# A change to a kernel

A Trainium2 kernel in raw Bass. Each change is traced through the code before it is run; then its result is given, and at the end why.

## The inputs

From the reference program:

~~~python
D_MODEL = 1024
BATCH = 1
SEQ = 512
DEPTH = 2
GRID_W = 64
CTX_LEN = 256
MIX_WIDTH = D_MODEL
F_GROUPS = 4
F_CH = MIX_WIDTH // 2 // F_GROUPS
F_WIDTH = F_GROUPS * F_CH
H_DIFF = 4
DH = MIX_WIDTH // 2 // H_DIFF // 2
DV = 2 * DH
QK_WIDTH = H_DIFF * 2 * DH
ATT_WIDTH = H_DIFF * DV
F0 = 0
Q0 = F0 + F_WIDTH
K0 = Q0 + QK_WIDTH
V0 = K0 + QK_WIDTH
G0 = V0 + ATT_WIDTH
EVEN_IN = G0 + MIX_WIDTH
CONV_WIDTH = MIX_WIDTH
CONV_K = 3
ODD_IN = 4 * CONV_WIDTH
N_EVEN = (DEPTH + 1) // 2
N_ODD = DEPTH // 2
ROPE_BASE = 10000.0
Q_BLOCK = 128
EPS = 1e-6
ATTN_SCALE = DH ** -0.5
HEAD_DIM = 64
A_HEADS = 8
A_KV = 2
B_HEADS = 8
B_KV = 2
C_HEADS = 16
D_FF = 2816
WINDOW = 128
NA_KH = 8
NA_KW = 16
ROPE_THETA = 10000.0
EVEN_IN_2 = (A_HEADS + 2 * A_KV + B_HEADS + 2 * B_KV) * HEAD_DIM
EVEN_OUT = (A_HEADS + B_HEADS) * HEAD_DIM
ODD_IN_2 = 3 * C_HEADS * HEAD_DIM
ODD_OUT = C_HEADS * HEAD_DIM
NEG_INF = -1e30
_drawn_inputs = setup_inputs
def setup_inputs(seed=0):
    out = dict(first_inputs(seed))
    for name, value in second_inputs(seed + 1).items():
        if name != "x":
            out[name + "_2"] = value
    return out
def setup_inputs(seed=0):
    import zlib
    import numpy as np
    out = dict(_drawn_inputs(seed))
    spreads = {}
    factors = {'even_q_norm': 8.0,
     'even_k_norm': 8.0,
     'even_lambda_q1': 8.0,
     'even_subln': 6.927,
     'mix_norm_2': 2.692,
     'a_q_norm_2': 8.0,
     'a_k_norm_2': 8.0,
     'b_sink_2': 64.0,
     'c_rel_bias_2': 7.107}
    for name, (base, spread) in spreads.items():
        noise = np.random.default_rng([zlib.crc32(name.encode()), seed]).standard_normal(out[name].shape)
        drawn = base * np.exp(spread * noise) if base else spread * noise
        out[name] = __import__('jax').numpy.asarray(drawn.astype(out[name].dtype))
    for name, factor in factors.items():
        out[name] = (out[name] * factor).astype(out[name].dtype)
    return out
~~~

## The kernel

This version passes the check below. Parts that the changes do not touch are left out, as marked.

~~~python
import math
from contextlib import ExitStack
import concourse.bass as bass
from concourse import mybir
import numpy as np
P = 128
F32 = mybir.dt.float32
F32R = mybir.dt.float32r
ALU = mybir.AluOpType
ACT = mybir.ActivationFunctionType
AX = mybir.AxisListType
D = 1024
TOK = 512
CTX = 256
KEYS = TOK + CTX
DH = 64
# ... lines 17 to 21 left out
KT = D // P
JT = DFF // P
GW = 8 * P
RAW = 4
SPLIT = 2
# ... lines 27 to 34 left out
RAW0, SPL0 = {}, {}
# ... lines 36 to 66 left out
def chunks_of(j):
    return [k for k in (j - 1, j, j + 1) if 0 <= k < 4]
BAND = [(j, k) for j in range(4) for k in chunks_of(j)]
def build(nc, wstream, vecs, lams, xt, ctxt, cmat, rope, dft, wmask, nmask, nbias, out):
    with ExitStack() as ctx:
        def sb(name, shape, dt=F32):
            return ctx.enter_context(nc.sbuf_tensor(name, shape, dt))
        def sem(name):
            return ctx.enter_context(nc.semaphore(name))
        raw = sb("raw", [P, RAW, GW])
        w_hi = sb("w_hi", [P, SPLIT, GW], F32R)
        w_lo = sb("w_lo", [P, SPLIT, GW], F32R)
# ... lines 79 to 83 left out
        tb = sb("tb", [P, 8, TOK])
        nb = sb("nb", [P, 5, TOK])
        par = sb("par", [P, 120])
        tiny = sb("tiny", [P, 64])
        still = sb("still", [P, 4])
        c_win = sb("c_win", [P, KT, 40])
        pb = ctx.enter_context(nc.psum_tensor("pb", [P, 8, 512], F32))
        ident, ones, bones, rot_axial, rot_1d = (mat[:, i, :] for i in range(5))
# ... lines 92 to 95 left out
        def vcol(name, i=0):
            return vec[:, VEC[name] + i:VEC[name] + i + 1]
# ... lines 98 to 107 left out
        H = [area(4096 * s, KT, TOK) for s in range(2)]
# ... lines 109 to 115 left out
        Y2 = [area(22528 + 4096 * s, KT, TOK) for s in range(2)]
# ... lines 117 to 120 left out
        O_P = [tb[:, :, :].rearrange("p a b -> p (a b)")[:, 3 * P * i:3 * P * (i + 1)] for i in range(10)]
        def bias_buffer(hp):
            if hp % 2:
                return nb[:, 0:2, :].rearrange("p a b -> p (a b)")[:, 0:6 * P]
            return rt[:, 2:4, :].rearrange("p a b -> p (a b)")[:, 2 * P:8 * P]
        def pbuf(u):
            return tb[:, 3 * (u % 2):3 * (u % 2) + 3, :].rearrange("p a b -> p (a b)")
        fold = tiny[:, 56:64]
        C_WIN = tb[:, 3, 0:KT * 14].rearrange("p (k c) -> p k c", k=KT)
        S_BANKS = ((0, 1), (4, 5))
# ... lines 131 to 142 stand in the diff
        s_ada = sem("ada_groups_multiplied")
        s_ev = sem("banks_evacuated")
        s_ld = {n: sem("loaded_" + n) for n in ("vec", "mat", "x", "ctx", "rope", "dft", "dftc", "x2", "wmask", "lams",
                                                 "nmask")}
        s_nb = [sem(f"loaded_bias{b}") for b in range(2)]
        s_dve = sem("dve_chain")
        s_csil = sem("c_silu")
        s_par = sem("params_ready")
        s_dft_hi, s_dft_lo = sem("dft_hi"), sem("dft_lo")
        s_fu_hi = sem("fourier_u_hi")
        s_f1, s_f2 = sem("fourier_step1"), sem("fourier_step2")
        s_fab_hi, s_fab_lo = sem("fourier_ab_hi"), sem("fourier_ab_lo")
        s_fo = sem("fourier_out")
        s_qsq, s_qss, s_qrot = sem("qk_square"), sem("qk_sums"), sem("qk_rotated")
        s_qrs, s_qm, s_qhi, s_qlo = sem("qk_rstd"), sem("qk_done"), sem("qk_hi"), sem("qk_lo")
        s_qcx = sem("k_ctx_evacuated")
        s_qgain = sem("qk_gained")
        s_vhi, s_vlo, s_vt = sem("v_hi"), sem("v_lo"), sem("v_turned")
        s_row = sem("modulation_rows")
        s_turned = sem("modulation_turned")
        s_czero = sem("c_windows_zeroed")
        s_cwin = sem("c_window_written")
        s_fold = sem("fold_matrix_written")
        s_zero = sem("band_corners_zeroed")
# ... lines 167 to 173 stand in the diff
        NORMS = ["n0", "n0c", "n1", "n2", "n3", "n4", "n5", "n6", "n7", "n8"]
        ns = {n: sem(f"norm_{n}") for n in ("sq", "acc", "ss", "ln", "rs", "t", "hi", "lo")}
        s_out = sem("stored")
        TILE0, tiles = {}, 0
        for name, n in [("gate_in", 8), ("fourier", 4), ("k", 4), ("q", 4), ("v", 4), ("even_out", 8),
                        ("odd_in", 32), ("odd_out", 8), ("ffn0", 52), ("even2", 12), ("even2_out", 8),
                        ("ffn1", 52), ("ffn2", 52), ("odd2_v", 8), ("odd2_qk", 16), ("odd2_out", 8),
                        ("ffn3", 52)]:
            TILE0[name] = tiles
            tiles += n
        FFN_X = {"ffn0": "n2", "ffn1": "n4", "ffn2": "n5", "ffn3": "n7"}
        FFN_NEXT = {"ffn0": "n3", "ffn1": "n5", "ffn2": "n6", "ffn3": "n8"}
        FFN_NUM = {"ffn0": 0, "ffn1": 1, "ffn2": 2, "ffn3": 3}
# ... lines 187 to 203 left out
        def _(sp):
            def free(seg, back, t=0):
                if seg.startswith("ada"):
                    base = 0 if seg == "ada0" else COUNT["ada0"]
                    sp.wait_ge(s_ada, t * RAW + (base + back + 1))
                else:
                    sp.wait_ge(s_split, t * RAW + (SPL0[seg] + back + 1))
            def load(g, j):
                src = wstream[g] if isinstance(g, int) else wstream[bass.ds(g, 1)].rearrange("o p c -> p (o c)")
                sp.dma_start(raw[:, j, :], src).then_inc(s_raw[j], 16)
            for n, (seg, groups) in enumerate(SEGMENTS):
# ... lines 215 to 220 left out
                if seg == "even2":
                    for i in range(RAW, groups):
                        free(seg, i - RAW)
                        load(RAW0[seg] + order[i], i % RAW)
                elif groups > RAW:
                    with sp.Fori(1, groups // RAW) as t:
                        for j in range(RAW):
                            free(seg, j - RAW, t)
                            load(t * RAW + (RAW0[seg] + j), j)
        @block.gpsimd
        def _(pool):
            pool.memset(still[:, :], 0.0).then_inc(s_still, 1)
            pool.wait_ge(s_still, 1)
            def split(g, n, t=0, guard=True):
                j = n % RAW
                pool.wait_ge(s_raw[j], t * 16 + 16 * (g // RAW + 1))
                if guard:
                    pool.wait_ge(s_group, t * RAW + (n - SPLIT + 1))
                pool.tensor_tensor(still[:, 0:1], still[:, 1:2], still[:, 2:3], ALU.add)
                pool.tensor_scalar(w_hi[:, n % SPLIT, :], raw[:, j, :], 1.0, 1.0, ALU.mult, ALU.mult)\
                    .then_inc(s_hi, 1)
                pool.wait_ge(s_hi, t * RAW + (n + 1))
# ... lines 243 to 248 stand in the diff
                n, first, at_mask = P * len(cs), (cs[0] - j + 1) * P, BAND.index((j, cs[0])) * P
                if j == 0:
                    pool.wait_ge(s_nb[hp % 2], 16 * (hp // 2 + 1))
                if w >= 5:
                    pool.wait_ge(ct["t"], 2 * (w - 5) + 2)
                for side in range(2):
                    b0 = 3 * P * side + first
                    pool.tensor_tensor(O_P[2 * (w % 5) + side][:, 0:n], bias_buffer(hp)[:, b0:b0 + n],
                                       masks[:, at_mask:at_mask + n], ALU.add).then_inc(ct["bm"], 1)
            for seg, groups in SEGMENTS:
                if seg.startswith("ada"):
                    continue
                g0, n0 = RAW0[seg], SPL0[seg]
                if seg == "even_out":
                    for u in range(16):
                        p = pbuf(u)[:, 0:KEYS]
                        pool.wait_ge(at["r"], u + 1)
                        pool.tensor_scalar(p, p, tiny[:, 24 + 2 * (u % 2):25 + 2 * (u % 2)], 1.0, ALU.mult, ALU.mult)\
                            .then_inc(at["p0"], 1)
                    for i in range(groups):
                        split(g0 + i, n0 + i)
                    continue
                if seg == "even2":
                    for i in range(groups):
                        split(g0 + i, n0 + i)
                        if 2 <= i < 6:
                            half = E_VP[(i - 2) // 2][i % 2]
                            pool.memset(half.rearrange("p s k c -> p (s k c)").bitcast(F32), 0.0).then_inc(s_zero, 1)
                    continue
# ... lines 278 to 289 stand in the diff
                        split(g0 + i, n0 + i)
                    continue
                if seg == "odd2_qk":
                    pool.wait_ge(s_ld["nmask"], 16)
                    pool.wait_ge(ns["lo"], norm0("n6", "lo") + KT)
                    for i in range(3):
                        split(g0 + i, n0 + i)
                    for w in range(32):
                        bias_mask(w)
                        i = 3 if w == 0 else (w + 7) // 2
                        if (w == 0 or w % 2 == 1) and i < groups:
                            split(g0 + i, n0 + i)
                    continue
                for j in range(RAW):
                    split(g0 + j, n0 + j, guard=n0 + j >= SPLIT)
                if groups > RAW:
                    with pool.Fori(1, groups // RAW) as t:
                        for j in range(RAW):
                            split(g0 + j, n0 + j, t)
        @block.tensor
        def _(pe):
            def arrived(n, t=0):
                pe.wait_ge(s_split, t + (n + 1))
# ... lines 313 to 315 left out
            def group(bank, n, rhs, ready=None, t=0, kn=KT, k0=0, first=True, last=True,
                      middle=None):
                arrived(n, t)
                for k in range(kn):
                    if middle and k == kn // 2:
                        middle()
                    if ready:
                        ready(k0 + k)
                    for i, (a, b) in enumerate(PASSES):
                        mm = pe.matmul(pb[:, bank, :], W[a][:, n % SPLIT, k * P:(k + 1) * P], rhs(b, k0 + k),
                                       start=(first and k == 0 and i == 0),
                                       stop=(last and k == kn - 1 and i == 2))
                mm.then_inc(s_group, 1)
            def two_groups(tile_no, n, rhs, ready):
# ... lines 330 to 334 left out
                for i, k in steps:
# ... lines 336 to 339 left out
                    if k == KT - 1:
                        mm.then_inc(s_group, 1)
# ... lines 342 to 347 left out
            for i in range(COUNT["ada0"]):
# ... lines 349 to 353 left out
                pe.wait_ge(s_raw[i % RAW], 16 * (i // RAW + 1))
# ... lines 355 to 365 left out
            def ada_pair(u):
                for i in (2 * u, 2 * u + 1):
                    g = RAW0["ada1"] + i
                    pe.wait_ge(s_raw[g % RAW], 16 * (g // RAW + 1))
# ... lines 370 to 496 left out
            def values_a(p, part):
                h, t0 = p // 2, 2 * (p % 2) * P
                if part == 0:
                    pe.wait_ge(at["lo"], 4 * p + 4)
# ... lines 501 to 508 left out
            def out_sums_a(h):
                pe.wait_ge(at["osq"], h + 1)
                pe.wait_ge(at["lo"], min(8 * h + 13, 32))
                pe.matmul(pb[:, 2, :], ones, nb[:, 1, :], start=True, stop=True).then_inc(at["oss"], 1)
            def even_out_half(m, k0):
# ... lines 514 to 519 left out
                if k0:
                    mm.then_inc(s_group, 1)
            pe.wait_ge(s_vlo, 2)
            pe.wait_ge(s_qlo, 12)
            for u in range(21):
# ... lines 525 to 537 left out
                if u >= 8 and u % 4 == 0:
                    if u == 20:
# ... lines 540 to 545 left out
                        pe.wait_ge(at["ylo"], 4)
# ... lines 547 to 549 left out
            for k in range(4, KT):
                pe.wait_ge(at["ylo"], k + 1)
# ... lines 552 to 568 left out
            for m in range(8):
                bank_free(TILE0["odd_out"] + m)
                group(m % 4, SPL0["odd_out"] + m, lambda b, k: YO[b][:, k, :],
                      (lambda k: pe.wait_ge(ht["ylo"], k + 1)) if m == 0 else None)
            def ffn(name):
                n0, t0, norm, i = SPL0[name], TILE0[name], FFN_X[name], FFN_NUM[name]
# ... lines 575 to 582 left out
                with pe.Fori(0, 2) as t:
                    for m in range(4):
                        bank_free(t0 + 44 + m, t * 4)
                        for c in range(3):
                            pe.wait_ge(ft["alo"], JT * i + min(8 * c + 8, JT))
                            group(m, n0 + 44 + 3 * m + c, lambda b, k: A_FFN[b][:, k, :], None, t * 12,
                                  kn=min(8, JT - 8 * c), k0=8 * c, first=(c == 0), last=(c == 2))
# ... lines 590 to 592 left out
            def even2_tile(m):
# ... lines 594 to 597 left out
                group(m % 4, SPL0["even2"] + m, lambda b, k: H[b][:, k, :], h_ready("n3") if m == 0 else None,
                      middle=extras)
            for m in range(11):
                even2_tile(m)
            def turn_v(i):
                pe.wait_ge(s_ev, TILE0["even2"] + 11 + i)
                for t in range(4):
                    mm = pe.transpose(pb[:, V_BANKS[i], t * P:(t + 1) * P], tb[:, 6 + i, t * P:(t + 1) * P], ident)
                mm.then_inc(s_vt, 1)
            def pair_b(w):
# ... lines 608 to 615 stand in the diff
                        rows = slice(64 * side, 64 * side + 64)
                        mm = pe.matmul(pb[:, S_BANKS[w % 2][side], 0:(hi - lo) * P],
                                       E_Q[g][a][rows, i, j * P:(j + 1) * P], E_K[g][b][rows, lo * P:hi * P],
                                       start=(q == 0), stop=(q == 2))
                        if q == 2:
                            mm.then_inc(bt["s"], 1)
            def turn_b(w):
                g, i, j = pair_b(w)
                for side in range(2):
                    n = 2 * w + side
# ... lines 626 to 634 stand in the diff
            def values_b(half, side):
# ... lines 636 to 643 stand in the diff
                        mm = pe.matmul(pb[:, 2, q0 * P:q1 * P], E_VP[g][a][:, side, k, :],
                                       E_PT[side][b][:, k, q0 * P:q1 * P],
                                       start=(side == 0 and c == 0 and q == 0),
                                       stop=(side == 1 and c == len(pieces) - 1 and q == 2))
                if side == 1:
# ... lines 649 to 655 stand in the diff
                    scores_b(w)
                if w == 0:
                    turn_v(0)
                if w == 1:
                    even2_tile(11)
                if w == 2:
# ... lines 662 to 677 stand in the diff
                pe.wait_ge(s_ev, TILE0["odd2_v"])
                for i in range(4):
                    n = SPL0["odd2_v"] + 4 * half + i
                    arrived(n)
                    for kk in range(2):
                        k = 2 * i + kk
                        if half == 0:
                            pe.wait_ge(ns["lo"], norm0("n6", "lo") + k + 1)
                        for t in range(4):
                            for q, (a, b) in enumerate(PASSES):
                                mm = pe.matmul(pb[:, 4 * half + t, :], H[a][:, k, t * P:(t + 1) * P],
                                               W[b][:, n % SPLIT, kk * TOK:(kk + 1) * TOK],
                                               start=(k == 0 and q == 0), stop=(k == KT - 1 and q == 2))
                    mm.then_inc(s_group, 1)
            def scores_c(w):
                hp, j = divmod(w, 4)
                if w >= 1:
                    pe.wait_ge(ct["mx"], w)
                pe.wait_ge(s_ev, TILE0["odd2_qk"] + 2 * hp + 2)
                lo, hi = chunks_of(j)[0], chunks_of(j)[-1] + 1
# ... lines 698 to 705 left out
            def turn_c(w):
                for side in range(2):
                    n = 2 * w + side
                    pe.wait_ge(ct["p"], n + 1)
                    if n >= 3:
                        pe.wait_ge(ct["lo"], n - 2)
# ... lines 712 to 716 left out
            def values_c(half, side):
                hp, which = divmod(half, 2)
                pe.wait_ge(ct["lo"], 4 * half + 2 + side + 1)
                if side == 0 and half >= 1:
                    pe.wait_ge(ct["ylo"], 2 * half)
# ... lines 722 to 728 left out
            def qk_piece(n):
# ... lines 730 to 737 left out
                if piece == 3:
                    mm.then_inc(s_group, 1)
# ... lines 740 to 752 left out
            for m in range(8):
                bank_free(TILE0["odd2_out"] + m)
                group(m % 4, SPL0["odd2_out"] + m, lambda b, k: O_VY[b][:, k, :],
                      (lambda k: pe.wait_ge(ct["ylo"], 4 * k + 4)) if m == 0 else None)
            ffn("ffn3")
        @block.scalar
        def _(act):
# ... lines 760 to 767 left out
            def norm_rstd(norm, bank=7, n=TOK, dst=rstd):
# ... lines 769 to 774 left out
                act.activation(dst[:, 0:n], sd[:, 0:n], ACT.Exp, scale=-0.5).then_inc(ns["rs"], 1)
            def norm_hi(norm, k, dst, t_in, shift=None):
                act.wait_ge(ns["t"], norm0(norm, "t") + k + 1)
                if shift is None:
                    act.activation(dst, t_in, ACT.Copy).then_inc(ns["hi"], 1)
                else:
                    act.activation(dst, t_in, ACT.Identity, bias=shift).then_inc(ns["hi"], 1)
# ... lines 782 to 857 left out
            for m in range(4):
                act.wait_ge(s_group, SPL0["q"] + m + 1)
                qk_square(8 + m, m % 4)
                qk_rest(8 + m, QA[0][:, m, :])
            for t in (4, 5, 0, 1, 2, 3):
                act.wait_ge(s_group, SPL0["v"] + 4)
                act.activation(VA[0][:, t, :], pb[:, t, :], ACT.Copy).then_inc(s_vhi, 1)
            act.wait_ge(s_lam, 2)
            act.activation(tiny[:, 4:6], tiny[:, 2:4], ACT.Exp).then_inc(s_lam, 1)
            for u in range(23):
                if u == 17:
                    act.wait_ge(s_ada, COUNT["ada0"] + COUNT["ada1"])
                    act.activation(tb[:, 7, :], pb[:, 0, :], ACT.Copy).then_inc(s_row, 1)
# ... lines 871 to 874 left out
                if u >= 9 and u % 4 == 1:
# ... lines 876 to 880 left out
                    act.activation(nb[:, 3, :], nb[:, 2, :], ACT.Exp, scale=-0.5).then_inc(at["ors"], 1)
                if u >= 10 and u % 4 == 2:
                    h = (u - 10) // 4
                    act.wait_ge(at["y"], h + 1)
                    act.activation(YA[0][:, 4 + h, :], nb[:, 4, :], ACT.Copy).then_inc(at["yhi"], 1)
                if 2 <= u < 18:
# ... lines 887 to 889 left out
                    for half in range(2):
                        act.wait_ge(at["t"], 2 * v + half + 1)
                        act.activation(PTA[v // 2 % 2][0][:, 3 * half:3 * half + 3, (v % 2) * P:(v % 2) * P + P],
                                       pb[:, 2 + half, 0:3 * P].rearrange("p (a b) -> p a b", a=3),
                                       ACT.Copy).then_inc(at["hi"], 1)
                if u < 16:
                    act.wait_ge(at["mx"], u + 1)
# ... lines 897 to 904 left out
                if 1 <= u < 5:
                    act.activation(YA[0][:, u - 1, :], x[:, u - 1, :], ACT.Copy).then_inc(at["yhi"], 1)
            act.wait_ge(at["ylo"], 8)
            act.dma_start(x[:, :, :], xt).then_inc(s_ld["x2"], 16)
            def next_norm(norm, m, evacuated):
                act.wait_ge(s_ev, evacuated)
                if norm in LATER:
# ... lines 912 to 914 left out
                    act.activation(tile(H[0], m), xtile(m), ACT.Copy, scale=scale).then_inc(ns["hi"], 1)
# ... lines 916 to 920 left out
            def hi_tiles(norm, shift=None, permute=False):
                for k in range(KT):
# ... lines 923 to 926 left out
                    if shift is None:
                        act.activation(dst, src, ACT.Copy).then_inc(ns["hi"], 1)
                    else:
                        act.activation(dst, src, ACT.Identity, bias=par[:, shift + k:shift + k + 1])\
                            .then_inc(ns["hi"], 1)
            tail("n1", TILE0["even_out"])
            hi_tiles("n1", 56)
            with act.Fori(0, 8) as t:
                act.wait_ge(s_group, t * 4 + (SPL0["odd_in"] + 4))
                act.activation(tb[:, 3, :], pb[:, 3, :], ACT.Silu).then_inc(ht["s"], 1)
                act.wait_ge(s_ev, t * 4 + (TILE0["odd_in"] + 4))
                act.activation(tile(YO[0], t), tb[:, 6, :], ACT.Copy).then_inc(ht["yhi"], 1)
# ... lines 939 to 957 left out
            for m in range(10):
                act.wait_ge(s_group, SPL0["even2"] + m + 1)
# ... lines 960 to 962 left out
                c += 1
            wm = nb[:, 1, 0:3 * P]
            act.dma_start(wm, wmask).then_inc(s_ld["wmask"], 16)
            def v_hi(i):
                act.wait_ge(s_vt, i + 1)
                act.wait_ge(s_zero, 2 * (i + 1))
                for side in range(2):
                    cols = slice(64 * side, 64 * side + 64)
# ... lines 971 to 983 stand in the diff
                        act.wait_ge(bt["o"], v // 2 - 1)
                    for side in range(2):
                        n = 2 * v + side
                        act.wait_ge(bt["t"], n + 1)
                        act.activation(E_PT[side][0][:, c0:c0 + cs, j * P:(j + 1) * P],
                                       pb[:, T_BANKS[n % 3], 0:cs * P].rearrange("p (a b) -> p a b", a=cs),
                                       ACT.Copy).then_inc(bt["hi"], 1)
                if w < 32:
# ... lines 992 to 1009 stand in the diff
            act.dma_start(rt[:, 0:3, :].rearrange("p a b -> p (a b)")[:, 0:1280], nmask)\
                .then_inc(s_ld["nmask"], 16)
            ffn("ffn1")
            ffn("ffn2")
            hi_tiles("n6", permute=True)
            for half in range(2):
                for t in range(4):
                    act.wait_ge(s_group, SPL0["odd2_v"] + 4 * half + 4)
                    act.activation(O_VY[0][:, 4 * half + 1:4 * half + 5, t * P:(t + 1) * P],
                                   pb[:, 4 * half + t, :].rearrange("p (a b) -> p a b", a=4), ACT.Copy)\
# ... lines 1020 to 1023 left out
            def qk_hi(m):
# ... lines 1025 to 1027 left out
                act.wait_ge(s_group, SPL0["odd2_qk"] + m + 1)
                act.activation(O_QK[i % 2][w][0], pb[:, m % 2, :], ACT.Copy, scale=SCALE if w == 0 else 1.0)\
# ... lines 1030 to 1034 left out
            for w in range(32 + 5):
                if w % 2 == 1 and (w + 3) // 2 < 16:
                    qk_hi((w + 3) // 2)
                if w >= 6 and w % 2 == 0:
# ... lines 1039 to 1041 left out
                    for side in range(2):
                        rows = slice(64 * side, 64 * side + 64)
                        act.activation(O_VY[0][rows, hp, 2 * P * which:2 * P * (which + 1)],
                                       pb[rows, 7, 2 * P * side:2 * P * (side + 1)], ACT.Copy).then_inc(ct["yhi"], 1)
                if 1 <= w < 33:
                    v = w - 1
                    act.wait_ge(ct["r"], v + 1)
                    for side in range(2):
                        p, col = O_P[2 * (v % 5) + side][:, 0:P * len(chunks_of(v % 4))], 40 + 2 * (v % 4) + side
                        act.activation(p, p, ACT.Copy, scale=tiny[:, col:col + 1]).then_inc(ct["p"], 1)
                if 2 <= w < 34:
                    v = w - 2
                    j = v % 4
                    c0, cs = chunks_of(j)[0], len(chunks_of(j))
                    if v % 2 == 0 and v >= 4:
                        act.wait_ge(ct["o"], 2 * (v // 2 - 1))
                    for side in range(2):
                        n = 2 * v + side
                        act.wait_ge(ct["t"], n + 1)
                        act.activation(O_PT[side][0][:, c0:c0 + cs, j * P:(j + 1) * P],
                                       pb[:, CT_BANKS[n % 3], 0:cs * P].rearrange("p (a b) -> p a b", a=cs),
                                       ACT.Copy).then_inc(ct["hi"], 1)
                if w < 32:
                    hp, j = divmod(w, 4)
                    act.wait_ge(ct["mx"], w + 1)
                    for side in range(2):
                        p, col = O_P[2 * (w % 5) + side][:, 0:P * len(chunks_of(j))], 2 * (w % 4) + side
                        act.activation(p, p, ACT.Exp, bias=tiny[:, 8 + col:9 + col],
                                       accum_out=tiny[:, 16 + col:17 + col]).then_inc(ct["e"], 1)
# ... lines 1071 to 1079 left out
        def _(dve):
            chain = [0]
            def link(ins):
                chain[0] += 1
                ins.then_inc(s_dve, 1)
                dve.wait_ge(s_dve, chain[0])
# ... lines 1086 to 1099 left out
            dve.wait_ge(ns["ss"], norm0("n0", "ss") + 1)
# ... lines 1101 to 1107 left out
            for which in range(2):
# ... lines 1109 to 1112 left out
                ins = dve.scalar_tensor_tensor(par[:, 16 + 8 * which:24 + 8 * which],
                                               par[:, 16 + 8 * which:24 + 8 * which], 1.0,
                                               vec[:, norm_g:norm_g + 8], ALU.add, ALU.mult)
            ins.then_inc(s_par, 1)
            dve.wait_ge(s_par, 1)
            def norm_now(norm, k, src, rs, scale, t_buf):
                if k >= 2:
                    dve.wait_ge(ns["lo"], norm0(norm, "lo") + k - 1)
                dve.scalar_tensor_tensor(t_buf, src, scale, rs, ALU.mult, ALU.mult).then_inc(ns["t"], 1)
# ... lines 1122 to 1125 left out
                    dve.tensor_tensor(dst_lo, t_buf, dst_hi, ALU.subtract).then_inc(ns["lo"], 1)
# ... lines 1127 to 1173 left out
            def qk_gain(c, bank):
# ... lines 1175 to 1178 left out
                ins = dve.tensor_scalar(tb[:, 0 if n == TOK else 5, 0:n], pb[:, bank, 0:n], scale, None, ALU.mult)
# ... lines 1180 to 1229 left out
            for u in range(23):
# ... lines 1231 to 1257 left out
                if 2 <= u < 18:
                    v = u - 2
                    for half in range(2):
                        cols = slice((v % 2) * P, (v % 2) * P + P)
# ... lines 1262 to 1285 left out
            def update(norm, m, bank, scale, permute=False):
# ... lines 1287 to 1289 left out
                dve.scalar_tensor_tensor(xm, src, scale, xm, ALU.mult, ALU.add).then_inc(s_ev, 1)
            def tail(norm, seg, groups_per_tile, group0, tile0, scale, permute=False, bank0=0):
                for m in range(8):
                    dve.wait_ge(s_group, group0 + groups_per_tile * (m + 1))
# ... lines 1294 to 1296 left out
                    if norm in LATER:
                        gain, i = LATER[norm]
                        dve.wait_ge(ns["hi"], norm0(norm, "hi") + m + 1)
                        dve.wait_ge(s_ev, tile0 + m + 1)
                        dve.scalar_tensor_tensor(H[1][:, m, :], x[:, m, :], vcol(gain, i + m),
                                                 H[0][:, m, :].bitcast(F32), ALU.mult, ALU.subtract)\
                            .then_inc(ns["lo"], 1)
                    norm_add(norm, m)
            def norm_tiles(norm, scale, shift=None, permute=False):
                dve.wait_ge(ns["rs"], norm0(norm, "rs") + 1)
                for k in range(KT + 1):
                    if k < KT:
                        norm_now(norm, k, x[:, k, :], rstd, scale(k), tb[:, k % 2, :])
                    if k >= 1:
                        q = k - 1
                        lo, hi, t_in = H[1][:, q, :], H[0][:, q, :].bitcast(F32), tb[:, q % 2, :]
                        if permute:
                            lo, hi, t_in = col_order(lo), col_order(hi), by_column(t_in)
# ... lines 1315 to 1322 left out
            with dve.Fori(0, 8) as t:
                def taps(w):
                    return vec[:, bass.ds(t + (VEC["conv_w"] + 8 * w), 1)]
                def linked(n, ins):
                    ins.then_inc(s_dve, 1)
                    dve.wait_ge(s_dve, t * LINKS + (chain0 + n))
                n0, t0 = SPL0["odd_in"], TILE0["odd_in"]
                dve.wait_ge(s_group, t * 4 + (n0 + 1))
                dve.tensor_copy(tb[:, 0, :], pb[:, 0, :]).then_inc(s_ev, 1)
                dve.wait_ge(s_group, t * 4 + (n0 + 2))
                dve.wait_ge(s_ev, t * 4 + (t0 + 1))
                dve.tensor_tensor(padded[:, 1:TOK + 1], tb[:, 0, :], pb[:, 1, :], ALU.mult).then_inc(s_ev, 1)
# ... lines 1335 to 1340 left out
                dve.wait_ge(s_group, t * 4 + (n0 + 3))
                dve.tensor_tensor(tb[:, 2, :], tb[:, 1, :], pb[:, 2, :], ALU.mult).then_inc(s_ev, 1)
                dve.wait_ge(ht["s"], t + 1)
                dve.wait_ge(s_ev, t * 4 + (t0 + 3))
                dve.tensor_tensor(tb[:, 6, :], tb[:, 2, :], tb[:, 3, :], ALU.mult).then_inc(s_ev, 1)
                dve.wait_ge(ht["yhi"], t + 1)
                dve.tensor_tensor(tile(YO[1], t), tb[:, 6, :], tile(YO[0], t).bitcast(F32), ALU.subtract)\
                    .then_inc(ht["ylo"], 1)
            chain[0] += 8 * LINKS
            tail("n2", "odd_out", 1, SPL0["odd_out"], TILE0["odd_out"], lambda m: par[:, 72 + m:73 + m])
            def ffn(name):
                n0, t0, i = SPL0[name], TILE0[name], FFN_NUM[name]
                dve.wait_ge(ns["rs"], norm0(FFN_X[name], "rs") + 1)
                with dve.Fori(0, JT // 2) as t:
                    for j in range(2):
                        dve.wait_ge(s_group, t * 4 + (n0 + 2 * j + 1))
                        dve.tensor_tensor(tb[:, j, :], pb[:, 2 * j, :], rstd, ALU.mult).then_inc(s_ev, 1)
                        dve.wait_ge(s_group, t * 4 + (n0 + 2 * j + 2))
                        dve.tensor_tensor(tb[:, 4 + j, :], pb[:, 2 * j + 1, :], rstd, ALU.mult).then_inc(s_ev, 1)
# ... lines 1360 to 1373 left out
            def v_copy(i):
                dve.wait_ge(s_group, SPL0["even2"] + 11 + i)
                dve.tensor_copy(tb[:, 6 + i, :], pb[:, 2 + i, :]).then_inc(s_ev, 1)
            c = 12
            for m in range(11):
                dve.wait_ge(s_group, SPL0["even2"] + m + 1)
# ... lines 1380 to 1385 left out
            def v_lo(i):
                dve.wait_ge(s_vhi, 6 + 2 * i + 2)
                for side in range(2):
                    cols = slice(64 * side, 64 * side + 64)
                    dve.tensor_tensor(E_VP[i][1][:, side, :, cols],
                                      pb[:, V_BANKS[i], :].rearrange("p (k c) -> p k c", k=4)[:, :, cols],
                                      E_VP[i][0][:, side, :, cols].bitcast(F32), ALU.subtract).then_inc(s_vlo, 1)
            wm = nb[:, 1, 0:3 * P]
            minus_sink = tiny[:, 48:56].rearrange("p (s i) -> p s i", s=2)
            link(dve.tensor_scalar(tiny[:, 48:56], vec[:, VEC["sink"]:VEC["sink"] + 8], -1.0, None, ALU.mult))
# ... lines 1396 to 1410 stand in the diff
                    dve.wait_ge(bt["s"], 2 * w + 2)
                    s0, s1 = S_BANKS[w % 2]
                    if g == 0:
                        dve.tensor_reduce(tiny[:, 8 + c:10 + c], pb[:, s0:s1 + 1, :], AX.X, ALU.max, negate=True)\
                            .then_inc(bt["mx"], 1)
                    else:
                        cs = chunks_of(j)
# ... lines 1418 to 1445 stand in the diff
                        n = 2 * v + side
                        dst = [E_PT[side][part][:, c0:c0 + cs, j * P:(j + 1) * P] for part in range(2)]
                        dve.wait_ge(bt["hi"], n + 1)
                        dve.tensor_tensor(dst[1], pb[:, T_BANKS[n % 3], 0:cs * P].rearrange("p (a b) -> p a b", a=cs),
                                          dst[0].bitcast(F32), ALU.subtract).then_inc(bt["lo"], 1)
            tail("n4", "even2_out", 1, SPL0["even2_out"], TILE0["even2_out"], lambda m: 1.0)
            ffn("ffn1")
            ffn("ffn2")
            norm_tiles("n6", lambda k: vcol("mix_g", 8 + k), permute=True)
            for half in range(2):
                for t in range(4):
                    dve.wait_ge(s_vhi, 10 + 4 * half + t + 1)
                    dst = [O_VY[s][:, 4 * half + 1:4 * half + 5, t * P:(t + 1) * P] for s in range(2)]
                    dve.tensor_tensor(dst[1], pb[:, 4 * half + t, :].rearrange("p (a b) -> p a b", a=4),
                                      dst[0].bitcast(F32), ALU.subtract).then_inc(s_ev, 1)
            def qk_lo(m):
                i, w = divmod(m, 2)
                dve.wait_ge(ct["qk_hi"], m + 1)
                dve.scalar_tensor_tensor(O_QK[i % 2][w][1], pb[:, m % 2, :], SCALE if w == 0 else 1.0,
                                         O_QK[i % 2][w][0].bitcast(F32), ALU.mult, ALU.subtract)\
# ... lines 1466 to 1468 left out
            for w in range(32 + 5):
                if w % 2 == 1 and (w + 3) // 2 < 16:
                    qk_lo((w + 3) // 2)
                if w >= 6 and w % 2 == 0:
                    half = (w - 6) // 2
                    hp, which = divmod(half, 2)
                    dve.wait_ge(ct["yhi"], 2 * half + 2)
                    for side in range(2):
                        rows, cols = slice(64 * side, 64 * side + 64), slice(2 * P * which, 2 * P * (which + 1))
                        dve.tensor_tensor(O_VY[1][rows, hp, cols], pb[rows, 7, 2 * P * side:2 * P * (side + 1)],
                                          O_VY[0][rows, hp, cols].bitcast(F32), ALU.subtract).then_inc(ct["ylo"], 1)
                if w < 32:
# ... lines 1481 to 1488 left out
                    dve.tensor_scalar(tiny[:, 8 + c:10 + c], tiny[:, b:b + 2], -1.0, None, ALU.mult)\
                        .then_inc(ct["mx"], 1)
                if 2 <= w < 34:
                    v = w - 2
                    j = v % 4
                    c0, cs = chunks_of(j)[0], len(chunks_of(j))
                    for side in range(2):
                        dst = [O_PT[side][part][:, c0:c0 + cs, j * P:(j + 1) * P] for part in range(2)]
                        n = 2 * v + side
                        dve.wait_ge(ct["hi"], n + 1)
                        dve.tensor_tensor(dst[1], pb[:, CT_BANKS[n % 3], 0:cs * P].rearrange("p (a b) -> p a b", a=cs),
                                          dst[0].bitcast(F32), ALU.subtract).then_inc(ct["lo"], 1)
                if w < 32:
                    c = 2 * (w % 4)
                    dve.wait_ge(ct["e"], 2 * w + 2)
                    dve.reciprocal(tiny[:, 40 + c:42 + c], tiny[:, 16 + c:18 + c]).then_inc(ct["r"], 1)
# ... lines 1505 to 1510 left out
def constants():
    f = np.float32
    ident, ones = np.eye(P, dtype=f), np.ones((P, P), f)
    head = np.kron(np.eye(2, dtype=f), np.ones((DH, DH), f))
# ... lines 1515 to 1524 left out
    half = DH // 2
# ... lines 1526 to 1547 left out
def kernel(**inputs):
# ... lines 1549 to 1590 left out
    def cols(v):
# ... lines 1592 to 1625 left out
~~~

## The check

Each version is built for the chip and then run in the instruction-level simulator with its race detector on. The run must end, and the outputs must be finite and agree with the reference within bounds. A version can fail by a data race, a semaphore race, a deadlock, NaN or inf, wrong values, a read of memory that it has not written, or a refusal by the build. The simulator fills memory that was never written with NaN and refuses most reads of bytes that still belong to an earlier tile.

## Change 1, to the kernel above

~~~diff
--- before.py
+++ after.py
@@ -131,12 +131,19 @@
         T_BANKS = (3, 6, 7)
         C_BANKS = (4, 5)
         CT_BANKS = (2, 3, 6)
-        P_ROWS = ((5, 3), (0, 1), (2, 4))
+        P_ROWS = ((5, 3), (0, 1), (2, 4), (6, 7))
+        SINK = 3 * P
+        def late(v):
+            return 2 if v < 14 else 3
+        def pair_late(w):
+            return [v for v in (w - 3, w - 2) if 0 <= v < 32 and v + late(v) == w]
+        def half_side(w):
+            return [s for s in (w - 5, w - 4) if 0 <= s < 32 and s + 2 + late(s) == w]
         V_BANKS = (2, 7)
         PASSES = ((0, 0), (0, 1), (1, 0))
         W = (w_hi, w_lo)
         s_raw = [sem(f"raw_loaded{i}") for i in range(RAW)]
-        s_hi = sem("w_hi_split")
+        s_hi, s_half = sem("w_hi_split"), sem("w_hi_half_split")
         s_still = sem("still_zero")
         s_split = sem("w_split")
         s_group = sem("groups_multiplied")
@@ -167,7 +174,7 @@
         s_lam = sem("lambda_exp")
         at = {n: sem("attn_" + n) for n in ("s", "mx", "e", "r", "p0", "p", "t", "hi", "lo", "o", "ob", "osq", "oss",
                                             "oln", "ors", "y", "yhi", "ylo")}
-        bt = {n: sem("attn2_" + n) for n in ("s", "mx", "e", "es", "r", "p", "t", "hi", "lo", "o", "yhi", "ylo")}
+        bt = {n: sem("attn2_" + n) for n in ("s", "mx", "e", "sink", "r", "p", "t", "hi", "lo", "o", "yhi", "ylo")}
         ct = {n: sem("attn3_" + n) for n in ("s", "mx", "e", "p", "t", "hi", "lo", "o", "yhi", "ylo", "qk_hi", "bm", "r")}
         ht = {n: sem("conv_" + n) for n in ("s", "yhi", "ylo")}
         ft = {n: sem("ffn_" + n) for n in ("s", "a", "ahi", "alo")}
@@ -243,6 +250,31 @@
                 pool.tensor_tensor(w_lo[:, n % SPLIT, :], raw[:, j, :], w_hi[:, n % SPLIT, :].bitcast(F32),
                                    ALU.subtract).then_inc(s_split, 1)
             masks = rt[:, 0:3, :].rearrange("p a b -> p (a b)")
+            def split_half(g, n, half):
+                j, cols = n % RAW, slice(half * TOK, (half + 1) * TOK)
+                pool.wait_ge(s_raw[j], 16 * (g // RAW + 1))
+                pool.wait_ge(s_group, n - SPLIT + 1)
+                pool.tensor_tensor(still[:, 0:1], still[:, 1:2], still[:, 2:3], ALU.add)
+                ins = pool.tensor_scalar(w_hi[:, n % SPLIT, cols], raw[:, j, cols], 1.0, 1.0, ALU.mult, ALU.mult)
+                if half == 0:
+                    ins.then_inc(s_half, 1)
+                    pool.wait_ge(s_half, 1)
+                else:
+                    ins.then_inc(s_hi, 1)
+                    pool.wait_ge(s_hi, n + 1)
+                ins = pool.tensor_tensor(w_lo[:, n % SPLIT, cols], raw[:, j, cols], w_hi[:, n % SPLIT, cols].bitcast(F32),
+                                         ALU.subtract)
+                if half == 1:
+                    ins.then_inc(s_split, 1)
+            def sinks(w):
+                if w >= 16 + 4:
+                    pool.wait_ge(bt["e"], 2 * (w - 4) + 2)
+                else:
+                    pool.wait_ge(bt["t"], 2 * (w - 4) + 2)
+                for side in range(2):
+                    h = 4 * side + (w % 16) // 4
+                    pool.tensor_tensor(tb[:, P_ROWS[w % 4][side], SINK:SINK + 1], vcol("sink", h), still[:, 1:2],
+                                       ALU.add).then_inc(bt["sink"], 1)
             def bias_mask(w):
                 hp, j = divmod(w, 4)
                 cs = chunks_of(j)
@@ -278,12 +310,14 @@
                 if seg == "even2_out":
                     split(g0, n0)
                     for w in range(32):
-                        if w == 30:
-                            split(g0 + 1, n0 + 1)
+                        if w in (5, 9):
+                            split_half(g0 + 1, n0 + 1, (w - 5) // 4)
                         n = TOK if w < 16 else P * len(chunks_of(w % 4))
+                        if 14 <= w < 30:
+                            sinks(w + 2)
                         pool.wait_ge(bt["r"], w + 1)
                         for side in range(2):
-                            p = tb[:, P_ROWS[w % 3][side], 0:n]
+                            p = tb[:, P_ROWS[w % 4][side], (0 if w < 16 else SINK - n):(n if w < 16 else SINK)]
                             pool.tensor_scalar(p, p, tiny[:, 40 + 2 * (w % 4) + side:41 + 2 * (w % 4) + side], 1.0,
                                                ALU.mult, ALU.mult).then_inc(bt["p"], 1)
                     for i in range(2, groups):
@@ -608,8 +642,10 @@
                 return w // 16, (w % 16) // 4, w % 4
             def scores_b(w):
                 g, i, j = pair_b(w)
-                if w >= 2:
+                if 2 <= w < 18:
                     pe.wait_ge(bt["e"], 2 * (w - 2) + 2)
+                elif w >= 18:
+                    pe.wait_ge(bt["mx"], w - 1)
                 lo, hi = (0, 4) if g == 0 else (chunks_of(j)[0], chunks_of(j)[-1] + 1)
                 for q, (a, b) in enumerate(PASSES):
                     for side in range(2):
@@ -626,9 +662,11 @@
                     pe.wait_ge(bt["p"], n + 1)
                     if n >= 3:
                         pe.wait_ge(bt["lo"], n - 2)
-                    for c in range(4 if g == 0 else len(chunks_of(j))):
+                    cs = 4 if g == 0 else len(chunks_of(j))
+                    off = 0 if g == 0 else SINK - cs * P
+                    for c in range(cs):
                         mm = pe.transpose(pb[:, T_BANKS[n % 3], c * P:(c + 1) * P],
-                                          tb[:, P_ROWS[w % 3][side], c * P:(c + 1) * P], ident)
+                                          tb[:, P_ROWS[w % 4][side], off + c * P:off + (c + 1) * P], ident)
                     mm.then_inc(bt["t"], 1)
             GLOBAL = [[(k, 2 * half, 2 * half + 2) for k in range(4)] for half in range(2)]
             BANDED = [[(1, 0, 2), (0, 0, 2), (2, 1, 2)], [(2, 2, 4), (3, 2, 4), (1, 2, 3)]]
@@ -636,8 +674,8 @@
                 head = half // 2
                 g = head // 4
                 pe.wait_ge(bt["lo"], 4 * half + 2 + side + 1)
-                if side == 0 and half % 2 == 0 and head >= 1:
-                    pe.wait_ge(bt["ylo"], head)
+                if side == 0 and half >= 2:
+                    pe.wait_ge(bt["ylo"], half - 1)
                 pieces = (BANDED if g else GLOBAL)[half % 2]
                 for c, (k, q0, q1) in enumerate(pieces):
                     for q, (a, b) in enumerate(PASSES):
@@ -649,7 +687,16 @@
                     mm.then_inc(bt["o"], 1)
             pe.wait_ge(s_ev, TILE0["even2"] + 10)
             pe.wait_ge(s_qlo, 17)
-            for w in range(32 + 4):
+            def out_piece(m, k0, k1):
+                arrived(SPL0["even2_out"] + m)
+                for k in range(k0, k1):
+                    pe.wait_ge(bt["ylo"], 2 * k + 2)
+                    for i, (a, b) in enumerate(PASSES):
+                        mm = pe.matmul(pb[:, m, :], W[a][:, (SPL0["even2_out"] + m) % SPLIT, k * P:(k + 1) * P],
+                                       Y2[b][:, k, :], start=(k == 0 and i == 0), stop=(k == KT - 1 and i == 2))
+                if k1 == KT:
+                    mm.then_inc(s_group, 1)
+            for w in range(32 + 5):
                 if w == 16:
                     pe.wait_ge(s_qlo, 22)
                 if w < 32:
@@ -662,16 +709,19 @@
                     turn_v(1)
                 if w == 3:
                     pe.wait_ge(s_vlo, 6)
-                if 2 <= w < 34:
-                    turn_b(w - 2)
-                if w >= 4:
-                    values_b((w - 4) // 2, w % 2)
-            for m in range(8):
+                for v in pair_late(w):
+                    turn_b(v)
+                for s in half_side(w):
+                    values_b(s // 2, s % 2)
+                if w == 34:
+                    pe.wait_ge(bt["mx"], 31)
+                    out_piece(0, 0, 6)
+            out_piece(1, 0, 6)
+            out_piece(0, 6, KT)
+            out_piece(1, 6, KT)
+            for m in range(2, 8):
                 bank_free(TILE0["even2_out"] + m)
-                if m == 2:
-                    pe.wait_ge(bt["ylo"], 8)
-                group(m % 4, SPL0["even2_out"] + m, lambda b, k: Y2[b][:, k, :],
-                      (lambda k: pe.wait_ge(bt["ylo"], k + 1)) if m == 0 else None)
+                group(m % 4, SPL0["even2_out"] + m, lambda b, k: Y2[b][:, k, :])
             ffn("ffn1")
             ffn("ffn2")
             for half in range(2):
@@ -971,13 +1021,14 @@
                     act.activation(E_VP[i][0][:, side, :, cols],
                                    pb[:, V_BANKS[i], :].rearrange("p (k c) -> p k c", k=4)[:, :, cols], ACT.Copy)\
                         .then_inc(s_vhi, 1)
-            for w in range(32 + 5):
-                if w >= 8 and w % 4 == 0:
-                    head = (w - 8) // 4
-                    act.wait_ge(bt["o"], 2 * head + 2)
-                    act.activation(Y2[0][:, head, :], pb[:, 2, :], ACT.Copy).then_inc(bt["yhi"], 1)
-                if 2 <= w < 34:
-                    v = w - 2
+            for w in range(32 + 6):
+                for s in half_side(w - 1):
+                    if s % 2 == 1:
+                        half = s // 2
+                        cols = slice(2 * P * (half % 2), 2 * P * (half % 2) + 2 * P)
+                        act.wait_ge(bt["o"], half + 1)
+                        act.activation(Y2[0][:, half // 2, cols], pb[:, 2, cols], ACT.Copy).then_inc(bt["yhi"], 1)
+                for v in pair_late(w):
                     j = v % 4
                     c0, cs = (0, 4) if v < 16 else (chunks_of(j)[0], len(chunks_of(j)))
                     if v % 2 == 0 and v >= 4:
@@ -992,18 +1043,18 @@
                     g, j = w // 16, w % 4
                     n = TOK if g == 0 else P * len(chunks_of(j))
                     act.wait_ge(bt["mx"], w + 1)
-                    if w >= 3:
-                        act.wait_ge(bt["t"], 2 * (w - 3) + 2)
+                    if w == 3:
+                        act.wait_ge(s_vt, 2)
+                    if g == 1:
+                        act.wait_ge(bt["sink"], 2 * (w - 16) + 2)
+                    elif w >= 4:
+                        act.wait_ge(bt["t"], 2 * (w - 4) + 2)
                     for side in range(2):
-                        p, col = tb[:, P_ROWS[w % 3][side], 0:n], 2 * (w % 4) + side
+                        p, col = tb[:, P_ROWS[w % 4][side], (0 if g == 0 else SINK - n):(n if g == 0 else SINK + 1)], \
+                            2 * (w % 4) + side
                         act.activation(p, pb[:, S_BANKS[w % 2][side], 0:n] if g == 0 else p, ACT.Exp,
                                        bias=tiny[:, 8 + col:9 + col], accum_out=tiny[:, 16 + col:17 + col])\
                             .then_inc(bt["e"], 1)
-                    if g == 1:
-                        for side in range(2):
-                            h, col = 4 * side + (w % 16) // 4, 2 * (w % 4) + side
-                            act.activation(tiny[:, 24 + col:25 + col], tiny[:, 8 + col:9 + col], ACT.Exp,
-                                           bias=vcol("sink", h)).then_inc(bt["es"], 1)
                 if w in (0, 2):
                     v_hi(w // 2)
             tail("n4", TILE0["even2_out"])
@@ -1396,15 +1447,9 @@
             def reciprocals(v):
                 c = 2 * (v % 4)
                 dve.wait_ge(bt["e"], 2 * v + 2)
-                total = tiny[:, 16 + c:18 + c]
-                if v >= 16:
-                    dve.wait_ge(bt["es"], 2 * (v - 16) + 2)
-                    b = 36 + 2 * (v % 2)
-                    link(dve.tensor_tensor(tiny[:, b:b + 2], total, tiny[:, 24 + c:26 + c], ALU.add))
-                    total = tiny[:, b:b + 2]
-                dve.reciprocal(tiny[:, 40 + c:42 + c], total).then_inc(bt["r"], 1)
-            for w in range(32 + 5):
-                if 1 <= w < 33 and w != 2:
+                dve.reciprocal(tiny[:, 40 + c:42 + c], tiny[:, 16 + c:18 + c]).then_inc(bt["r"], 1)
+            for w in range(32 + 6):
+                if 1 <= w < 17 and w != 2:
                     reciprocals(w - 1)
                 if w < 32:
                     g, i, j, c = w // 16, (w % 16) // 4, w % 4, 2 * (w % 4)
@@ -1418,28 +1463,31 @@
                         n, first = P * len(cs), (cs[0] - j + 1) * P
                         if w == 16:
                             dve.wait_ge(s_ld["wmask"], 16)
-                        dve.wait_ge(bt["t"], 2 * (w - 3) + 2)
+                        dve.wait_ge(bt["t"], 2 * (w - 4) + 2)
                         b = 32 + 2 * (w % 2)
                         for side in range(2):
-                            link(dve.tensor_tensor_reduce(tb[:, P_ROWS[w % 3][side], 0:n],
+                            link(dve.tensor_tensor_reduce(tb[:, P_ROWS[w % 4][side], SINK - n:SINK],
                                                           pb[:, S_BANKS[w % 2][side], 0:n], wm[:, first:first + n],
                                                           1.0, -3.0e38, ALU.add, ALU.max,
                                                           tiny[:, b + side:b + side + 1]))
                         dve.scalar_tensor_tensor(tiny[:, 8 + c:10 + c], tiny[:, b:b + 2], -1.0, minus_sink[:, :, i],
                                                  ALU.mult, ALU.min).then_inc(bt["mx"], 1)
+                if 17 <= w < 33:
+                    reciprocals(w - 1)
                 if w == 1:
                     v_lo(0)
                     reciprocals(1)
                     v_copy(1)
                 if w == 3:
                     v_lo(1)
-                if w >= 8 and w % 4 == 0:
-                    head = (w - 8) // 4
-                    dve.wait_ge(bt["yhi"], head + 1)
-                    dve.tensor_tensor(Y2[1][:, head, :], pb[:, 2, :], Y2[0][:, head, :].bitcast(F32),
-                                      ALU.subtract).then_inc(bt["ylo"], 1)
-                if 2 <= w < 34:
-                    v = w - 2
+                for s in half_side(w - 1):
+                    if s % 2 == 1:
+                        half = s // 2
+                        cols = slice(2 * P * (half % 2), 2 * P * (half % 2) + 2 * P)
+                        dve.wait_ge(bt["yhi"], half + 1)
+                        dve.tensor_tensor(Y2[1][:, half // 2, cols], pb[:, 2, cols],
+                                          Y2[0][:, half // 2, cols].bitcast(F32), ALU.subtract).then_inc(bt["ylo"], 1)
+                for v in pair_late(w):
                     j = v % 4
                     c0, cs = (0, 4) if v < 16 else (chunks_of(j)[0], len(chunks_of(j)))
                     for side in range(2):
~~~

### Trace

1. Hunks in order.
- Constants: `P_ROWS` gains row pair (6, 7), so the period goes from 3 to 4. `SINK` = 384. `late`, `pair_late` and `half_side` schedule the turns and value sums. `s_half` is new.
- `bt`: "es" goes, "sink" comes.
- Pool helpers: `split_half` (w_hi, w_lo by halves) and `sinks` (column 384 of the P rows).
- Pool even2_out: split of group n0+1 moves from w=30 to w=5 and 9. `sinks(w+2)` runs for w=14..29. Banded P sits at 384-n..384.
- `scores_b`: from w=18 it waits on "mx" instead of "e".
- `turn_b`: new rows and offset.
- `values_b`: waits `ylo >= half-1` from half 2.
- PE loop: 37 steps, `out_piece` on banks 0 and 1.
- ACT: bank 2 evacuated per half, exp spans the sink column.
- DVE: reciprocal without the sink add, per-half `ylo`, shifted P.

2. Schedule by hand. `pair_late`: w=2 gives 0, w=15 gives 13, w=16 gives none, w=17 gives 14, w=34 gives 31. `half_side`: w=4 gives 0, w=17 gives 13, w=18 gives none, w=19 gives 14, w=36 gives 31. PE reaches 36 with `range(32 + 5)`. ACT and DVE use `half_side(w - 1)` up to w=37. Every turn and value sum occurs once, in order.

3. Rows 6 and 7 at w=3: do they still hold v? `v_copy` writes `tb[:, 6 + i, :]` and `turn_v` reads it. ACT has `if w == 3: act.wait_ge(s_vt, 2)`, and both turns are issued by PE step 2. Closed. For w=4..15, `bt["t"]` at 2(w-4)+2 covers the last reader of the same rows.

4. Sink column. For w=16..19, `sinks` waits for the transposes of w-4, which read all 512 columns. For w>=20, transposes stop at column 384, so waiting `bt["e"]` of w-4 covers the last user of column 384. ACT waits `bt["sink"]` at 2(w-16)+2 and `mx` at w+1 before reading 384-n..384 inclusive, all of it written. Head `4*side + (w % 16)//4` agrees with the "(s i)" layout of `minus_sink`. The accumulator therefore sums scores plus exp(sink-max), which is what the removed "es" add supplied.

5. Does Pool's wait in `sinks` deadlock? Pool w=14 runs sinks(16), waiting t>=26, the turn of 12, whose P was scaled at w=12. Pool w=17 runs sinks(19), waiting t>=32, the turn of 15 at PE step 18. That follows scores 18, which need mx>=17, that is DVE step 16. No wait there needs Pool step 17. Pool w=29 runs sinks(31), waiting e of 27, which needs sink 27, done at Pool step 25. Closed.

6. DVE order at w>=16: mx(w) waits t of w-4, turned at PE step w-1 (w>=18). That needs r of w-4, from DVE step w-3, and lo of w-5, made by DVE step w-2. Both come earlier. At w=17, the reciprocal of 16 follows mx(17), which needs scores 17 and so e>=32, ACT step 15. No cycle.

7. `split_half` with n = n0+1: `s_group >= n0` is met by tile 11 of even2 at PE step 1. `s_half` is used once, to 1. `s_hi` continues at n0+2 = n+1. The half-0 w_lo write carries no increment; is it covered by `s_split`? The Trainium skill states each Q7 core works through its instructions in order and an instruction completes only when all eight cores are done, so the later increment covers it. Both halves write separate columns, and each w_lo follows a wait on its own w_hi.

8. Score banks. From w=18, `mx >= w-1` says DVE has finished reading the pair of w-2; the banded exp reads SBUF. `out_piece(0, ...)` at w=34 waits mx>=31, so scores 30 in banks 0 and 1 are read. Its `ylo` wait up to 12 concerns halves 0..11, evacuated by DVE step 29. The two pieces use separate banks, so `start` in bank 1 leaves bank 0's bits alone. Bank 2 for m=2 follows `ylo >= 16`. Closed.

9. Bank 2 in `values_b`. Half 0 writes columns 0..255 and half 1 columns 256..511; the start flag of half 1 clears bits but not data, and half 0 is complete, so values hold. Are the new per-half reads ordered against the next half's writes? ACT reads `pb[:, 2, cols]` after `bt["o"] >= half+1`, DVE after `yhi`. PE starts a half under `pe.wait_ge(bt["ylo"], half - 1)`. For half 1 there is no ylo wait at all; for half 2 only ylo>=1, half 0's evacuation.

10. Look for another order, with half 1: PE issues values_b(1, 0) at step 6. Its other wait is lo>=7, from DVE step 5 (v=3). ACT's copy of half 0 comes from `half_side(5)`, which is s=1, at ACT step 6; DVE's subtraction is at DVE step 6. The remaining PE waits at step 6 are e of 4, p of 4 and lo of 3, all produced without ACT's or DVE's step-6 evacuation. So nothing orders PE's write of bank 2, columns 256..511, against ACT's and DVE's reads of bank 2, columns 0..255. Likewise half 2 overlaps the evacuation of half 1.

11. ACT against DVE: ACT's read of half h waits o>=h+1, which implies ylo only to h-1. DVE may still be reading half h-1, so two reads of bank 2 can meet too.

12. Do disjoint columns excuse this? No byte is shared: halves of equal parity are separated by `ylo >= half-1`. But the Trainium skill's PSUM page says two engines on one bank and 32-partition quadrant collide even at disjoint columns, and says to guard by bank. All 128 partitions are touched by both sides. The removed wait `half % 2 == 0 and head >= 1` with the whole-head copy kept reads and writes of bank 2 apart. The check counts a PSUM bank conflict as a race.

13. Likelihood of real overlap: DVE's subtraction in step w comes after mx(w), which waits for scores(w). PE goes from those scores to the turns and then to twelve 256-column matmuls in bank 2. With sixteen halves, an overlap is likely.

14. Weighing: row reuse, sink column, reciprocals, split and schedule all close. The standing fault is bank 2, written by PE for one half while ACT and DVE evacuate the previous half, with no wait between them. The doubt is whether the detector judges by bank or only by bytes, since the bytes are disjoint. The forecast is a data race through a PSUM bank conflict; failing that, a pass.

Verdict before the run: it fails with a data race (chance of passing: 42 in 100).

### Result

The version failed with a data race.

~~~text
PsumBankConflict: PSUM bank conflict (core 0): PE WRITE(pb) and the earlier Activation READ(pb) both use PSUM bank 2, partitions 0-31, and nothing orders them: the earlier instruction is Activation instruction #376 and engine PE is only synchronized with Activation instructions through #372.
Prior Instruction I-10572 : ACT Activation wait:S[attn2_o]>=1 out=[dt.float32r@ar_set+22528:[[30720, 128], [1, 256]]] in=[dt.float32@pb_set+1024:[[4096, 128], [1, 256]], 0, 1, 0] func=ActivationFunctionType.Copy  update:S[attn2_yhi]++1
Current Instruction I-5374 :  PE Matmult wait:S[attn2_lo]>=7 out=[dt.float32@pb_set+1280:[[4096, 128], [1, 256]]] in=[dt.float32r@ar_set+256:[[30720, 128], [1, 256]], dt.float32r@ar_set+13312:[[30720, 128], [1, 128]]] start_tensor_calc=True stop_tensor_calc=False tile_size=(128, 128) tile_position=(0, 0) 
~~~

## Trying a fix

Steps 9 to 12 found it: PE's matmul, whose `attn2_lo>=7` and offset 1280 mark half 1, writes bank 2 while Activation #376, waiting `attn2_o>=1`, reads half 0 at 1024. Raising `half - 1` to `half` orders every half against both readers.

~~~diff
--- before.py
+++ after.py
@@ -675,6 +675,6 @@
                 g = head // 4
                 pe.wait_ge(bt["lo"], 4 * half + 2 + side + 1)
-                if side == 0 and half >= 2:
-                    pe.wait_ge(bt["ylo"], half - 1)
+                if side == 0 and half >= 1:
+                    pe.wait_ge(bt["ylo"], half)
                 pieces = (BANDED if g else GLOBAL)[half % 2]
                 for c, (k, q0, q1) in enumerate(pieces):
~~~

`ylo >= half` follows the DVE read, which follows `yhi`, so both readers of the previous half finish before PE writes bank 2; ACT's next read is then ordered too. At PE step 6 the wait needs ACT and DVE step 6 evacuations, which need only earlier sums and scores 6, already issued; steps 19, 21 and 35 also close. The main remaining risk is a second fault in the split, sink column or left-out lines. Chance of passing: 84 in 100.

The patched version passed the check.

The run confirms the cure at every half; the patched version was not run on a chip. PE waits for both readers of the previous half before it reuses bank 2, which gives up the overlap of that half's evacuation with the next half's sums; copies by halves stay. The forecast's "need only earlier sums and scores 6" is false: at DVE step 6 `reciprocals(w - 1)` also waits for `e` of 5.

## Why change 1 failed

What decides is bank and 32-partition quadrant, the rule of the Trainium skill's PSUM page; disjoint columns do not excuse it. Before the change one copy per head waited for both of its halves, and PE waited for the subtraction before the next head, so nobody read bank 2 while PE wrote it.

A chip would be harmed whenever the accesses overlap: the skill measured collisions at disjoint columns, with wrong reads and error 1004.

The trace in hindsight. Steps 10 and 12 decided it: the first found the missing order, the second supplied the bank rule.

Step 11 is false in general: "implies ylo only to h-1", "DVE may still be reading half h-1". For halves 1 to 14 DVE has finished half h-1 by then, through ACT's own earlier `mx` wait or `turn_b`'s `lo` wait. It holds at half 15 alone: PE there has waited `ylo` >= 14 and `lo` >= 64, and DVE makes both increments before it subtracts half 14. The failing run stopped before that pair of reads; the patched version orders it, since half 15's sums wait for `ylo` >= 15.

The failing run settles step 14's doubt: the checker judges by bank. Step 7's group numbers rest on left-out `SPL0` lines. Step 13's "twelve 256-column matmuls" holds for the `GLOBAL` pieces alone: a `BANDED` side has nine matmuls, three of them 128 columns wide.

To carry over. When a change evacuates a PSUM bank in parts while matmuls fill its other columns, check that any two accesses by different engines to the same bank and quadrant are ordered, reads against reads included, because the bank and quadrant decide, not the columns. Here that means that each half's sums wait for both readers of the previous half.
